# A change to a kernel

A Trainium2 kernel in raw Bass. Each change is traced through the code before it is run; then its result is given, and at the end why.

## The inputs

From the reference program:

~~~python
D_MODEL = 1024
BATCH = 1
SEQ = 1024
DEPTH = 1
CONV_CH = D_MODEL // 2
CONV_WIDTH = 31
N_HEADS = 8
HEAD_DIM = 64
ATTN_WIDTH = N_HEADS * HEAD_DIM
D_FF = ((8 * D_MODEL // 3 + 255) // 256) * 256
Q_BLOCK = 128
EPS = 1e-6
COL_SIZES = (2 * CONV_CH,
             ATTN_WIDTH,
             ATTN_WIDTH,
             ATTN_WIDTH,
             N_HEADS,
             D_MODEL,
             D_MODEL)
IN_COLS = sum(COL_SIZES)
COL_SPLITS = tuple(int(s) for s in np.cumsum(COL_SIZES)[:-1])
CTX_LEN = 256
GRID_W = 64
ATTN_HEADS = 4
ATTN_HEAD_DIM = 64
ATTN_V_DIM = 2 * ATTN_HEAD_DIM
ATTN_QK_W = ATTN_HEADS * 2 * ATTN_HEAD_DIM
ATTN_V_W = ATTN_HEADS * ATTN_V_DIM
CONV_W = 512
CONV_K = 3
MIX_W = ATTN_V_W + CONV_W
PROJ_W = 2 * ATTN_QK_W + ATTN_V_W + 3 * CONV_W
ROPE_BASE = 10000.0
ROT_AXIS = ATTN_HEAD_DIM // 2
N_EXPERTS = 16
CAP_FACTOR = 2
D_EXPERT = 1024
_drawn_inputs = setup_inputs
def setup_inputs(seed=0):
    out = dict(first_inputs(seed))
    for name, value in second_inputs(seed + 1).items():
        if name != "x":
            out[name + "_2"] = value
    return out
def setup_inputs(seed=0):
    import zlib
    import numpy as np
    out = dict(_drawn_inputs(seed))
    spreads = {}
    factors = {'g_conv_ln': 3.253,
     'b_conv_ln': 3.644,
     'g_q': 5.788,
     'g_k': 4.73,
     'norm_post_ffn_2': 4.774,
     'lambda_q1_2': 3.608,
     'lambda_q2_2': 8.0,
     'lambda_k2_2': 8.0,
     'subln_g_2': 5.965}
    for name, (base, spread) in spreads.items():
        noise = np.random.default_rng([zlib.crc32(name.encode()), seed]).standard_normal(out[name].shape)
        drawn = base * np.exp(spread * noise) if base else spread * noise
        out[name] = __import__('jax').numpy.asarray(drawn.astype(out[name].dtype))
    for name, factor in factors.items():
        out[name] = (out[name] * factor).astype(out[name].dtype)
    return out
~~~

## The kernel

This version passes the check below. Parts that the changes do not touch are left out, as marked.

~~~python
from contextlib import ExitStack
import numpy as np
import concourse.bass as bass
from concourse import mybir
ALU = mybir.AluOpType
ACT = mybir.ActivationFunctionType
F32 = mybir.dt.float32
F32R = mybir.dt.float32r
U32 = mybir.dt.uint32
AX = mybir.AxisListType
P = 128
S = 1024
D = 1024
NT = S // P
EPS = 1e-6
NEG = -1e30
KB = 256
CAP = 128
NE = 16
CTX = 256
FF = 2816
NF = FF // P
MISC = 1720
class Queue:
    def __init__(self, engine, sem):
        self.engine, self.sem, self.count, self.seen = engine, sem, 0, {}
    def wait(self, *tickets):
        for t in tickets:
            if t is None:
                continue
            if isinstance(t, list):
                self.wait(*t)
                continue
            sem, value = t
            if self.seen.get(sem.name, 0) < value:
                self.seen[sem.name] = value
                self.engine.wait_ge(sem, value)
    def do(self, fn):
        self.count += 1
        fn(self.engine).then_inc(self.sem, 1)
        return self.sem, self.count
    def run(self, fn):
        fn(self.engine)
class Landing:
    def __init__(self, sem):
        self.sem, self.count = sem, 0
    def dma(self, queue, out, in_):
        self.count += 16
        queue.engine.dma_start(out, in_).then_inc(self.sem, 16)
        return self.sem, self.count
def program(nc, a, out):
    ctx = ExitStack()
    with ctx:
        _program(nc, ctx, a, out)
def _program(nc, ctx, a, out):
    sem = lambda n: ctx.enter_context(nc.semaphore(n))
    pe, dve, act, pool, sp = (
        Queue(e, sem(n)) for e, n in ((nc.tensor, "s_pe"), (nc.vector, "s_dve"), (nc.scalar, "s_act"),
                                      (nc.gpsimd, "s_pool"), (nc.sync, "s_sp")))
    base = (nc.sbuf_base + 31) // 32 * 32
    misc = nc.alloc_sbuf_tensor_at("misc", [P, MISC], F32, offset=base + 201 * 1024)
    cvR = nc.alloc_sbuf_tensor_at("cvr", [P, 32], F32R, offset=base + 201 * 1024 + MISC * 4)
    ps = ctx.enter_context(nc.psum_tensor("ps", [P, 8, 512], F32))
    dram = lambda n, *shape: nc.dram_tensor(n, shape, F32, kind="Internal").ap()
# ... lines 65 to 67 left out
    def land(name):
        if name not in landings:
            landings[name] = Landing(sem("d_" + name))
        return landings[name]
    places = {}
    def view(dtype, kb, shape):
        n = int(np.prod(shape))
        o = int(kb * 1024)
        assert o + 4 * n <= 201 * 1024
        name = f"{'r' if dtype == F32R else 'f'}{o}_{n}"
        if name not in places:
            places[name] = nc.alloc_sbuf_tensor_at(name, [P, n], dtype, offset=base + o)
        v = places[name][:, 0:n]
        if len(shape) == 2:
            v = v.rearrange("p (a b) -> p a b", a=shape[0])
        return v
    reg = lambda kb, *shape: view(F32, kb, shape)
    regR = lambda kb, *shape: view(F32R, kb, shape)
    pair = lambda hi, lo, *shape: (regR(hi, *shape), regR(lo, *shape))
    mpos = [0]
    def m(*shape):
        n = int(np.prod(shape))
        v = misc[:, mpos[0]:mpos[0] + n]
        mpos[0] += n
        assert mpos[0] <= MISC, mpos
        if len(shape) == 2:
            v = v.rearrange("p (a b) -> p a b", a=shape[0])
        return v
    pe_now = lambda: (pe.sem, pe.count)
    everyone = lambda: [(q.sem, q.count) for q in (pe, dve, act, pool) if q.count]
    bfree = [None] * 8
    bnext = [0]
    def bank():
        b = bnext[0] % 8
        bnext[0] += 1
        pe.wait(bfree[b])
        return b
    def mm(o, l, r, start, stop, last):
        fn = lambda e: e.matmul(o, l, r, start=start, stop=stop, skip_group_check=True)
        return pe.do(fn) if last else pe.run(fn)
    def mm3(o, l, r, start, stop, last):
        mm(o, l[0], r[0], start, False, False)
        mm(o, l[0], r[1], False, False, False)
        return mm(o, l[1], r[0], False, stop, last)
    at = lambda p, *idx: (p[0][idx], p[1][idx])
    def tr(o, i, ident_, last):
        fn = lambda e: e.transpose(o, i, ident_)
        return pe.do(fn) if last else pe.run(fn)
    def split(src, dst, waits, free=None):
        hi, lo = dst
        act.wait(*waits)
        act.wait(free)
        t = act.do(lambda e: e.activation(hi, src, ACT.Copy))
        dve.wait(*waits)
        dve.wait(t, free)
        return dve.do(lambda e: e.tensor_tensor(lo, src, hi.bitcast(F32), ALU.subtract))
    def split_psum(src, dst, scale, waits, free=None):
        hi, lo = dst
        act.wait(*waits)
        act.wait(free)
        if scale is None:
            t = act.do(lambda e: e.activation(hi, src, ACT.Copy))
        else:
            t = act.do(lambda e: e.activation(hi, src, ACT.Copy, scale=scale))
        dve.wait(*waits)
        dve.wait(t, free)
        if scale is None:
            return dve.do(lambda e: e.tensor_tensor(lo, src, hi.bitcast(F32), ALU.subtract))
        return dve.do(lambda e: e.scalar_tensor_tensor(out=lo, in0=src, scalar=scale, in1=hi.bitcast(F32),
                                                       op0=ALU.mult, op1=ALU.subtract))
    wparts = regR(169, 3, 2048)
    class Stream:
        def __init__(self, raw, parts, size, name, start=None):
            self.raw, self.parts, self.size, self.name = raw, parts, size, name
            self.specs, self.loaded, self.made, self.used = [], 0, 0, 0
            self.landed, self.ready = {}, {}
            self.raw_free, self.part_free = [start] * len(raw), [start] * len(parts)
            self.free, self.retired, self.where = list(range(len(parts))), [], {}
        def add(self, *specs):
            self.specs += specs
        def load(self):
            while self.loaded < len(self.specs) and self.loaded < self.made + len(self.raw):
                i, r = self.loaded, self.loaded % len(self.raw)
                self.loaded += 1
                sp.wait(self.raw_free[r])
                off = 0
                for c, n, src in self.specs[i]:
                    v = reg(self.raw[r], self.size)[:, off:off + c * n]
                    self.landed[i] = land(f"{self.name}{r}").dma(sp, v.rearrange("p (c n) -> p c n", c=c), src)
                    off += c * n
                assert off <= self.size
        def slot(self, p_):
            if self.parts[p_] in (169, 177, 185) and self.size == 1024 and self.name == "w":
                both = wparts[:, p_, :]
            else:
                both = regR(self.parts[p_], 2 * self.size)
            return both[:, 0:self.size], both[:, self.size:2 * self.size]
        def lend(self, kb, ticket):
            self.parts.append(kb)
            self.part_free.append(ticket)
            self.free.append(len(self.parts) - 1)
        def retire(self, p_):
            self.retired.append(p_)
            self.free = [x for x in self.free if x != p_]
        def make(self, ahead):
            self.load()
            while self.made < len(self.specs) and self.made <= self.used + ahead and self.free:
                i, r, p_ = self.made, self.made % len(self.raw), self.free.pop(0)
                self.where[i] = p_
                n = sum(c * k for c, k, _ in self.specs[i])
                src = reg(self.raw[r], self.size)[:, 0:n]
                dst = tuple(x[:, 0:n] for x in self.slot(p_))
                t = split(src, dst, [self.landed[i]], self.part_free[p_])
                self.ready[i] = t
                self.raw_free[r] = t
                self.made += 1
                self.load()
        def get(self, ahead=3):
            self.make(ahead)
            i = self.used
            self.used += 1
            assert i in self.ready
            pe.wait(self.ready[i])
            out_, off = [], 0
            for c, n, _ in self.specs[i]:
                out_.append(tuple(x[:, off:off + c * n].rearrange("p (c n) -> p c n", c=c)
                                  for x in self.slot(self.where[i])))
                off += c * n
            return self.where[i], out_
        def done(self, slot, ticket):
            self.part_free[slot] = ticket
            if slot not in self.retired:
                self.free.append(slot)
    ident = m(P)
    ones = m(P)
    tri = m(P)
    mask = m(P)
    nhalf = m(64)
    zt = pool.do(lambda e: e.memset(misc[:, 0:MISC], 0.0))
    pool.wait(zt)
    t_ident = pool.do(lambda e: e.affine_select(out=ident, in_=ident, compare_op=ALU.not_equal, fill=1.0, base=0,
                                                pattern=[[-1, P]], channel_multiplier=1))
    t_mask = pool.do(lambda e: e.affine_select(out=mask, in_=mask, compare_op=ALU.is_ge, fill=NEG, base=0,
                                               pattern=[[-1, P]], channel_multiplier=1))
    t_ones = pool.do(lambda e: e.memset(ones, 1.0))
    t_nhalf = pool.do(lambda e: e.memset(nhalf, -0.5))
    pool.wait(t_ones)
    t_tri = pool.do(lambda e: e.affine_select(out=tri, in_=ones, compare_op=ALU.is_ge, fill=0.0, base=0,
                                              pattern=[[1, P]], channel_multiplier=-1))
    consts = [t_ident, t_mask, t_ones, t_nhalf, t_tri]
    x_in = a["x"].rearrange("o s d -> (o s) d")
    xa = lambda i: reg(64 + 4 * i, D)
    xa_t = [land(f"x{i}").dma(sp, xa(i), x_in[i * P:(i + 1) * P, :]) for i in range(8)]
    w_in = a["w_in"][0].rearrange("(c p) n -> p c n", p=P)
    ws = Stream([153, 157, 161], [169, 177, 185], 1024, "w")
    for mt in range(4):
        ws.add([(8, P, w_in[:, :, 512 + mt * P:512 + (mt + 1) * P])], [(8, P, w_in[:, :, mt * P:(mt + 1) * P])])
    ws.add([(8, 8, w_in[:, :, 2560:2568])])
    ws.load()
    rows_a = reg(104, P)
    rows_b = reg(104.5, P)
    crow = reg(105, P)
    colsA = m(56)
    colsB = m(124)
    bfb = m(8)
    gqk = m(2)
    L = land("rows")
    vec = lambda v: v.rearrange("o (c p) -> (o c) p", p=P)
    ra = 0
    where = {}
    for name in ("g_mix", "g_ffn", "norm_pre_mix_2", "norm_pre_ffn_2", "b_dw", "g_conv_ln", "b_conv_ln"):
        v = vec(a[name])
        where[name] = ra
        L.dma(act, rows_a[ra:ra + v.shape[0], :], v)
        ra += v.shape[0]
    where["conv_w"] = ra
    L.dma(act, rows_a[ra:ra + 12, :], a["conv_w_2"].rearrange("o w (c p) -> (o w c) p", p=P))
    ra += 12
    assert ra == 56
    L.dma(act, crow[0:8, :], a["c_2"].rearrange("o (c p) -> (o c) p", p=P))
    L.dma(act, crow[8:16, :], a["c_ctx_2"].rearrange("(c p) -> c p", p=P))
    t_rows = L.dma(act, rows_b[0:124, :], a["w_dw"].rearrange("o w (c p) -> (o w c) p", p=P))
    act.wait(zt)
    L = land("small")
    L.dma(act, bfb, a["b_forget"].to_broadcast([P, 8]))
    L.dma(act, gqk[0:64, 0:1], a["g_q"].rearrange("o d -> d o"))
    t_small = L.dma(act, gqk[0:64, 1:2], a["g_k"].rearrange("o d -> d o"))
    dve.wait(zt)
    t_g1 = dve.do(lambda e: e.memset(gqk[64:66, :], 1.0))
    dve.wait(t_small)
    t_gq = dve.do(lambda e: e.tensor_scalar(gqk[0:64, 0:1], gqk[0:64, 0:1], 0.125, None, ALU.mult))
    ss4 = m(8, 4)
    ss = m(8)
    inv = m(8)
    def rms_inv(n0, n1, size, waits):
        dve.wait(*waits)
        t = dve.do(lambda e: e.tensor_scalar(ss[:, n0:n1], ss[:, n0:n1], 1.0 / size, EPS, ALU.mult, ALU.add))
        pool.wait(t, t_nhalf)
        return pool.do(lambda e: e.tensor_tensor(inv[:, n0:n1], ss[:, n0:n1], nhalf[:, 0:n1 - n0], ALU.pow))
    def xhat(src, scratch, i0, i1, t_inv):
        dve.wait(t_inv)
        for i in range(i0, i1):
            t = dve.do(lambda e: e.tensor_scalar(scratch(i), src(i), inv[:, i:i + 1], None, ALU.mult))
        return t
    t_ss = []
    for i in range(8):
        act.wait(xa_t[i], t_ss[i - 2] if i > 1 else None)
        t_ss.append(act.do(lambda e: e.activation(reg(96 + 4 * (i % 2), D), xa(i), ACT.Square,
                                                  accum_out=ss[:, i:i + 1])))
    x_hat = []
    for i0 in (0, 4):
        t_inv = rms_inv(i0, i0 + 4, 1024.0, t_ss[i0:i0 + 4])
        x_hat.append(xhat(xa, xa, i0, i0 + 4, t_inv))
    pe.wait(t_rows, *consts)
    act.wait(t_rows)
    b = bank()
    tr(ps[:, b, 0:56], rows_a[0:56, :], ident[0:56, 0:56], False)
    tr(ps[:, b, 64:188], rows_b[0:124, :], ident[0:124, 0:124], False)
    t = tr(ps[:, b, 192:208], crow[0:16, :], ident[0:16, 0:16], True)
    dve.wait(t)
    dve.do(lambda e: e.tensor_copy(colsA, ps[:, b, 0:56]))
    t_cols = dve.do(lambda e: e.tensor_copy(colsB, ps[:, b, 64:188]))
    cf = m(8, 2)
    act.wait(t_cols)
    t = act.do(lambda e: e.activation(cf.rearrange("p k r -> p r k"),
                                      ps[:, b, 192:208].rearrange("p (r k) -> p r k", r=2), ACT.Silu))
    bfree[b] = t
    cv = cvR[:, 0:32].rearrange("p (k r) -> p k r", r=4)
    act.wait(t)
    t = act.do(lambda e: e.activation(cv[:, :, 0:2], cf, ACT.Copy))
    dve.wait(t)
    t_cv = dve.do(lambda e: e.tensor_tensor(cv[:, :, 2:4], cf, cv[:, :, 0:2].bitcast(F32), ALU.subtract))
    col = lambda name, i: colsA[:, where[name] + i:where[name] + i + 1]
    act.wait(t_cols, t_gq, t_g1)
    def turned(scratch, dst, i0, i1, gains, biases, temps, t_xh, dst_free, gain_t=None):
        done, late = [], []
        def low():
            k, v, d, t_hi = late.pop()
            dve.wait(t_hi)
            temps[k][1] = dve.do(lambda e: e.tensor_tensor(d[1], v, d[0].bitcast(F32), ALU.subtract))
            done.append(temps[k][1])
        pe.wait(t_xh)
        n = (i1 - i0) * P
        for f in range(8):
            b = bank()
            for i in range(i0, i1):
                t = tr(ps[:, b, (i - i0) * P:(i - i0 + 1) * P], scratch(i)[:, f * P:(f + 1) * P], ident, i == i1 - 1)
            d = at(dst, slice(None), f, slice(i0 * P, i1 * P))
            if biases is None:
                bfree[b] = split_psum(ps[:, b, 0:n], d, gains(f), [t, gain_t], dst_free)
                done.append(bfree[b])
            else:
                k = f % len(temps)
                v = temps[k][0][:, 0:n]
                dve.wait(t, gain_t, temps[k][1])
                t = dve.do(lambda e: e.tensor_scalar(v, ps[:, b, 0:n], gains(f), biases(f), ALU.mult, ALU.add))
                bfree[b] = t
                act.wait(t, dst_free)
                t_hi = act.do(lambda e: e.activation(d[0], v, ACT.Copy))
                if late:
                    low()
                late.append((k, v, d, t_hi))
                dve.wait(dst_free)
        if late:
            low()
        return done
    HT = pair(0, 32, 8, 1024)
    HT_done = []
    for i0 in (0, 4):
        if i0:
            ws.make(2)
        t_xh = x_hat[i0 // 4]
        HT_done.append(turned(xa, HT, i0, i0 + 4, lambda f: col("g_mix", f), None, None, t_xh, None))
    xa_last = pe_now()
    zero = reg(113, D)
    t = pool.do(lambda e: e.memset(zero, 0.0))
    pool.wait(t)
    lz = land("ffz")
    for i in range(NT):
        t_ffz = lz.dma(pool, ff_dram[i * P:(i + 1) * P, :], zero)
    CA = reg(121, 4, 1024)
    CO = reg(137, 4, 1024)
    t_glu = []
    for mt in range(4):
        c = CA[:, mt, :]
        s, (wg,) = ws.get()
        for hf in range(2):
            pe.wait(HT_done[hf])
            h_ = slice(hf * 512, (hf + 1) * 512)
            b = bank()
            for k in range(8):
                t = mm3(ps[:, b, :], at(wg, slice(None), k), at(HT, slice(None), k, h_), k == 0, k == 7, k == 7)
            act.wait(t)
            t1 = act.do(lambda e: e.activation(c[:, h_], ps[:, b, :], ACT.Sigmoid))
            bfree[b] = t1
        ws.done(s, t)
        s, (wa,) = ws.get()
        for hf in range(2):
            h_ = slice(hf * 512, (hf + 1) * 512)
            b = bank()
            for k in range(8):
                t = mm3(ps[:, b, :], at(wa, slice(None), k), at(HT, slice(None), k, h_), k == 0, k == 7, k == 7)
            dve.wait(t1, t)
            t2 = dve.do(lambda e: e.tensor_tensor(c[:, h_], ps[:, b, :], c[:, h_], ALU.mult))
            bfree[b] = t2
            t_glu.append(t2)
        ws.done(s, t)
    conv = {"n": 0, "t": [None] * 4}
    def conv_steps(n):
        for _ in range(n):
            k = conv["n"]
            if k >= 124:
                return
            conv["n"] += 1
            tap, ct = k // 4, k % 4
            w, sh = 30 - tap, tap
            wc = colsB[:, w * 4 + ct:w * 4 + ct + 1]
            if tap == 0:
                dve.wait(*t_glu)
                t = dve.do(lambda e: e.tensor_scalar(CO[:, ct, :], CA[:, ct, :], wc, col("b_dw", ct), ALU.mult,
                                                     ALU.add))
            else:
                dve.wait(conv["t"][ct])
                t = dve.do(lambda e: e.scalar_tensor_tensor(out=CO[:, ct, sh:], in0=CA[:, ct, 0:S - sh], scalar=wc,
                                                            in1=CO[:, ct, sh:], op0=ALU.mult, op1=ALU.add))
            conv["t"][ct] = t
    zf, zb, lf, Lp, cc, ncc = m(64), m(64), m(64), m(8, 8), m(8, 8), m(8, 8)
    s, (wf,) = ws.get()
    pe.wait(*HT_done)
    fgT = reg(105, 1024)
    for hf in range(2):
        b = bank()
        for k in range(8):
            t = mm3(ps[0:8, b, :], at(wf, slice(None), k), at(HT, slice(None), k, slice(hf * 512, hf * 512 + 512)),
                    k == 0, k == 7, k == 7)
        act.wait(t)
        bfree[b] = t_fg = act.do(lambda e: e.copy(fgT[0:8, hf * 512:(hf + 1) * 512], ps[0:8, b, :]))
    ws.done(s, t)
    pe.wait(t_fg)
    b = bank()
    for i in range(NT):
        t = tr(ps[:, b, i * 8:i * 8 + 8], fgT[0:8, i * P:(i + 1) * P], ident[0:8, 0:8], i == 7)
    dve.wait(t, t_small)
    t = dve.do(lambda e: e.tensor_tensor(zf.rearrange("p (a b) -> p a b", a=8),
                                         ps[:, b, 0:64].rearrange("p (a b) -> p a b", a=8),
                                         bfb.rearrange("p (o b) -> p o b", o=1).to_broadcast([P, 8, 8]), ALU.add))
    bfree[b] = t
    dve.wait(t)
    t = dve.do(lambda e: e.tensor_scalar(zb, zf, -1.0, None, ALU.mult))
    dve.wait(t)
    t = dve.do(lambda e: e.tensor_tensor(zb, zb, zf, ALU.max))
    act.wait(t)
    t = act.do(lambda e: e.activation(zb, zb, ACT.Exp, scale=-1.0))
    act.wait(t)
    t = act.do(lambda e: e.activation(zb, zb, ACT.Ln, bias=1.0))
    dve.wait(t)
    t = dve.do(lambda e: e.scalar_tensor_tensor(out=lf, in0=zf, scalar=0.0, in1=zb, op0=ALU.min, op1=ALU.subtract))
    dve.wait(t)
    for i in range(1, 8):
        t = dve.do(lambda e: e.tensor_tensor(Lp[:, i, :], Lp[:, i - 1, :], lf[:, (i - 1) * 8:i * 8], ALU.add))
        dve.wait(t)
    t_lp = t
    QT = reg(64, 2, 1024)
    KT = reg(72, 2, 1024)
    VV = reg(80, 8, P)
    QK = [reg(84 + 1.03125 * j, 4, 66) for j in range(2)]
    SQ = [reg(86.0625 + 1 * j, 256) for j in range(2)]
    OM = [reg(88.0625, P), m(P)]
    PB = [reg(89 + 4 * j, 1024) for j in range(2)]
    PT = [reg(97 + 4 * j, 8, P) for j in range(2)]
    OT = reg(105, 4, 1024)
    st4 = [m(4), m(4)]
    iv4 = [m(4), m(4)]
    nmax = [m(1), m(1)]
    rsum = [m(1), m(1)]
    rinv = [m(1), m(1)]
    pool.wait(xa_last)
    for j in range(2):
        pool.do(lambda e: e.memset(QK[j][:, 0:2, 64:65], 1.0))
        t_aug = pool.do(lambda e: e.memset(QK[j][:, 2:4, 65:66], 1.0))
    qk_free = [None, None]
    sq_rd = [None, None]
    att_done = [xa_last]
    OT_done = []
    pb_free, pt_free, om_free = [None, None], [None, None], [None, None]
    for g in range(4):
        for q in range(3):
            ws.add([(8, P, w_in[:, :, 1024 + q * 512 + g * P:1024 + q * 512 + (g + 1) * P])])
    ws.load()
    def cumulate():
        pe.wait(t_lp)
        b = bank()
        mm(ps[:, b, 0:64], ones, Lp.rearrange("p a b -> p (a b)"), True, False, False)
        t = mm(ps[:, b, 0:64], tri, lf, False, True, True)
        dve.wait(t)
        dve.do(lambda e: e.tensor_copy(cc.rearrange("p a b -> p (a b)"), ps[:, b, 0:64]))
        t_cc = dve.do(lambda e: e.tensor_scalar(ncc.rearrange("p a b -> p (a b)"), ps[:, b, 0:64], -1.0, None,
                                                ALU.mult))
        bfree[b] = t_cc
        pool.wait(t_cc)
    def project(g):
        slots = [ws.get(2 - q)[0] for q in range(3)]
        assert sorted(slots) == [0, 1, 2]
        w = lambda k: (wparts[:, :, k * P:(k + 1) * P], wparts[:, :, 1024 + k * P:1024 + (k + 1) * P])
        seg = dict(enumerate(slots))
        tt = []
        for i in range(NT):
            b = bank()
            for k in range(8):
                t = mm3(ps[:, b, 0:384], at(HT, slice(None), k, slice(i * P, (i + 1) * P)), w(k), k == 0, k == 7,
                        k == 7)
            if i == NT - 1:
                for s_ in range(3):
                    ws.done(s_, t)
            if g == 0 and i == 0:
                cumulate()
            j = i % 2
            if i >= 2:
                turn_qk(*tt[i - 2])
            pq, pk, pv_ = (ps[:, b, seg[q] * P:(seg[q] + 1) * P] for q in range(3))
            act.wait(t, sq_rd[j], xa_last)
            act.do(lambda e: e.activation(SQ[j][:, 0:P], pq, ACT.Square))
            t1 = act.do(lambda e: e.activation(SQ[j][:, P:2 * P], pk, ACT.Square))
            act.wait(*att_done)
            tv = act.do(lambda e: e.copy(VV[:, i, :], pv_))
            dve.wait(t1)
            t2 = dve.do(lambda e: e.tensor_reduce(st4[j], SQ[j].rearrange("p (h d) -> p h d", h=4), AX.X, ALU.add))
            sq_rd[j] = t2
            dve.wait(t2)
            t2 = dve.do(lambda e: e.tensor_scalar(st4[j], st4[j], 1.0 / 64, EPS, ALU.mult, ALU.add))
            pool.wait(t2)
            t3 = pool.do(lambda e: e.tensor_tensor(iv4[j], st4[j], nhalf[:, 0:4], ALU.pow))
            pool.wait(qk_free[j], t_aug)
            hs = lambda x: x[:, i, 2 * g:2 * g + 2].rearrange("p (h o) -> p h o", o=1)
            pool.do(lambda e: e.tensor_copy(QK[j][:, 0:2, 65:66], hs(cc)))
            t4 = pool.do(lambda e: e.tensor_copy(QK[j][:, 2:4, 64:65], hs(ncc)))
            dve.wait(t3, qk_free[j], tv)
            for q, src in ((0, pq), (1, pk)):
                t5 = dve.do(lambda e: e.tensor_tensor(
                    QK[j][:, 2 * q:2 * q + 2, 0:64], src.rearrange("p (h d) -> p h d", h=2),
                    iv4[j][:, 2 * q:2 * q + 2].rearrange("p (h o) -> p h o", o=1).to_broadcast([P, 2, 64]),
                    ALU.mult))
            bfree[b] = [t5, tv]
# ... lines 511 to 514 left out
    def turn_qk(i, j, t4, t5, tv):
# ... lines 516 to 522 left out
        act.wait(t, *att_done)
        act.do(lambda e: e.activation(QT[0:66, :, sl], v[:, 0:2, :], ACT.Copy, scale=gqk[0:66, 0:1]))
        ta = act.do(lambda e: e.activation(KT[0:66, :, sl], v[:, 2:4, :], ACT.Copy, scale=gqk[0:66, 1:2]))
        bfree[b] = ta
        return [ta, tv]
    def attention(g, ready):
# ... lines 529 to 531 left out
        def qk(u):
            i, h = units[u]
            kw = (i + 1) * P
            b0 = 0 if u % 2 == 0 else 2
            pe.wait(bfree[b0], bfree[b0 + 1])
            for c0 in range(0, kw, 512):
# ... lines 538 to 551 left out
        def turn_p(u):
# ... lines 553 to 556 left out
            for c0 in range(0, i + 1, 4):
# ... lines 558 to 560 left out
                for c in range(n):
                    t = tr(ps[:, b, c * P:(c + 1) * P], PB[j][:, (c0 + c) * P:(c0 + c + 1) * P], ident, c == n - 1)
                q = act if c0 == 0 else dve
                q.wait(t, pt_free[j])
                o, i_ = PT[j][:, c0:c0 + n, :].rearrange("p a b -> p (a b)"), ps[:, b, 0:n * P]
                bfree[b] = (act.do(lambda e: e.copy(o, i_)) if c0 == 0 else
                            dve.do(lambda e: e.tensor_copy(o, i_)))
                ts.append(bfree[b])
# ... lines 569 to 586 left out
        def turn_o(i):
            pe.wait(st[("o", i)], bfree[7])
            t = tr(ps[:, 7, 0:P], OM[om[i]], ident, True)
            om_free[om[i]] = t
            act.wait(t, t_ffz)
            bfree[7] = act.do(lambda e: e.copy(OT[:, g, i * P:(i + 1) * P], ps[:, 7, 0:P]))
            OT_done.append(bfree[7])
# ... lines 594 to 613 left out
    GA = reg(64, 8, 1024)
# ... lines 615 to 618 left out
    for mt in range(8):
        cs = slice(mt * P, (mt + 1) * P)
        ws.add([(8, P, w_in[:, :, 3592 + mt * P:3592 + (mt + 1) * P])],
               [(4, P, wco[:, :, cs]), (4, P, wao[:, :, cs])])
    ws.load()
    rs = reg(96, 1024)
    CN = (lambda ct: view(F32R, 100 if ct == 0 else 193 + 4 * (ct - 1) if ct < 3 else 165, [1024]),
# ... lines 626 to 668 left out
    def ln_apply():
        for c in range(4):
            OS_done.append(split(OT[:, c, :], (OTh[:, c, :], OTl[:, c, :]), [*OT_done, ln["last"]]))
        for ct, hf, v, tm in t_cn:
            act.wait(tm)
            t = act.do(lambda e: e.activation(v, v, ACT.Silu, bias=col("b_conv_ln", ct), scale=col("g_conv_ln", ct)))
            h_ = slice(hf * 512, (hf + 1) * 512)
            CN_done.append(split(v, (CN[0](ct)[:, h_], CN[1](ct)[:, h_]), [t, att1_last]))
# ... lines 677 to 736 left out
    X = reg(105, 8, 1024)
    pool.wait(merge_last)
    X_in = [land(f"xr{i}").dma(pool, X[:, i, :], x_in[i * P:(i + 1) * P, :]) for i in range(8)]
    MS = pair(0, 32, 8, 1024)
# ... lines 741 to 747 left out
    def residual(q, i, b, waits, square):
        qs = slice(q * 256, (q + 1) * 256)
        dve.wait(*waits)
        bfree[b] = dve.do(lambda e: e.tensor_tensor(X[:, i, qs], ps[:, b, 0:256], X[:, i, qs], ALU.add))
        if square:
            act.wait(bfree[b], jk_t[i % 2])
            jk_t[i % 2] = act.do(lambda e: e.activation(jk[i % 2], X[:, i, qs], ACT.Square,
                                                        accum_out=ss4[:, i, q:q + 1]))
            return jk_t[i % 2]
    jk, jk_t = [reg(165, 256), reg(166, 256)], [None, None]
    X_t = {}
    for q in range(4):
        s0, (w0,) = ws.get()
        s1, (w1,) = ws.get()
        for i in range(NT):
            b = bank()
            for k in range(8):
                if q == 0 and i == 0:
                    pe.wait(MS_done[k])
                w = at(w0, slice(None), k) if k < 4 else at(w1, slice(None), k - 4)
                t = mm3(ps[:, b, 0:256], at(MS, slice(None), k, slice(i * P, (i + 1) * P)), w, k == 0, k == 7,
                        k == 7)
# ... lines 770 to 775 left out
    def norm_start(scratch, free):
        out_ = []
        for i0 in (0, 4):
            for i in range(i0, i0 + 4):
                dve.wait(X_t[i])
            t = dve.do(lambda e: e.tensor_reduce(ss[:, i0:i0 + 4], ss4[:, i0:i0 + 4, :], AX.X, ALU.add))
            t_inv = rms_inv(i0, i0 + 4, 1024.0, [t])
            dve.wait(free)
            out_.append(xhat(lambda i: X[:, i, :], scratch, i0, i0 + 4, t_inv))
        return out_
# ... lines 786 to 811 left out
    for ct in range(4):
        for o in (2048, 2560, 1536):
            ws.add([(8, P, w2[:, :, o + ct * P:o + (ct + 1) * P])])
    ws.load()
    H2 = pair(0, 32, 8, 1024)
    scr = lambda i: reg(64 + 4 * i, D)
# ... lines 818 to 829 left out
    def ada():
# ... lines 831 to 837 left out
        b = an[1]
        pe.wait(t_cv)
        for k in range(4 * hf_, 4 * hf_ + 4):
            w = at(w0, slice(None), k - 4 * hf_)
            mm(ps[0:4, b, 0:256], cv[:, k, 0:4], w[0], k == 0, False, False)
            t = mm(ps[0:2, b, 0:256], cv[:, k, 0:2], w[1], False, k == 7, k in (3, 7))
        ws.done(s0, t)
        if hf_ == 0:
# ... lines 846 to 848 left out
        bfree[b] = t
# ... lines 850 to 859 left out
    XC = pair(137, 145, 8, CTX)
# ... lines 861 to 885 left out
        bfree[b] = t
        dve.wait(t)
        def gain(dst, name, c0):
            g0 = colsA[:, where[name]:where[name] + 8]
            return dve.do(lambda e: e.scalar_tensor_tensor(out=dst, in0=modT[:, c0:c0 + 8], scalar=1.0, in1=g0,
                                                           op0=ALU.add, op1=ALU.mult))
# ... lines 892 to 906 left out
    def turn_context():
        tmps = [[reg(104, 256), arow_free], [reg(168, 256), None]]
        late_["XC"] = turned(lambda i: xc[i], XC, 0, 2, lambda f: mgc[:, f:f + 1], lambda f: shift(32, f), tmps,
                             late_["s"], late_["s"], late_["mg"])
    for gi, fs in enumerate(groups):
        A = [pair(slots6[j], slots6[j] + 4, 1024) for j in range(len(fs))]
# ... lines 913 to 916 left out
        for fi, f in enumerate(fs):
            s0, (wg,) = ws.get()
            vs = []
            for hf in range(2):
# ... lines 921 to 927 left out
                act.wait(t, v[1])
                t1 = act.do(lambda e: e.activation(v[0], ps[:, b, :], ACT.Silu))
                bfree[b] = t1
                vs.append((v, t1, h_))
# ... lines 932 to 952 left out
        for q in range(4):
# ... lines 954 to 956 left out
            for i in range(NT):
                b = bank()
                for f in range(nf):
                    w = at(w0, slice(None), f) if f < 3 else at(w1, slice(None), f - 3)
                    t = mm3(ps[:, b, 0:256], (A[f][0][:, i * P:(i + 1) * P], A[f][1][:, i * P:(i + 1) * P]), w,
                            f == 0, f == nf - 1, f == nf - 1)
                if i == NT - 1:
                    ws.done(s0, t)
                    ws.done(s1, t)
                X_t[i] = residual(q, i, b, [t, X_t[i] if gi == 0 and q == 0 else None], last)
                if i == NT - 1:
                    ws.make(3)
# ... lines 969 to 987 left out
        bfree[b] = act.do(lambda e: e.copy(K2c[:, mt, :], ps[:, b, 0:CTX]))
        kc_done.append(bfree[b])
    for q in range(2):
        s0, (w0,) = ws.get()
        s1, (w1,) = ws.get()
        for i in range(2):
            b = bank()
            for k in range(8):
                w = at(w0, slice(None), k) if k < 4 else at(w1, slice(None), k - 4)
                t = mm3(ps[:, b, 0:256], at(XC, slice(None), k, slice(i * P, (i + 1) * P)), w, k == 0, k == 7, k == 7)
            act.wait(t)
# ... lines 999 to 1003 left out
    XN = pair(0, 32, 8, 1024)
# ... lines 1005 to 1015 left out
    COS = reg(137, 1024)
    SIN = reg(141, 1024)
    QR = [reg(96 + 2 * j, 512) for j in range(4)]
# ... lines 1019 to 1028 left out
    def rope(j, t1, d, h_):
        pe.wait(t1, t_cs)
        b = bank()
        t = mm(ps[:, b, :], rot, QR[j], True, True, True)
        dve.wait(t, t_cs, t_x3)
        t2 = dve.do(lambda e: e.tensor_tensor(d, ps[:, b, :], SIN[:, h_], ALU.mult))
        bfree[b] = t2
        t3 = dve.do(lambda e: e.tensor_tensor(QR[j], QR[j], COS[:, h_], ALU.mult))
        dve.wait(t2, t3)
        t4 = dve.do(lambda e: e.tensor_tensor(d, d, QR[j], ALU.add))
        qr_free[j] = t4
        QK2_done.append(t4)
    for dst in (Q2, K2):
        for mt in range(4):
            s, (w,) = ws.get()
            for hf in range(2):
# ... lines 1045 to 1051 left out
                act.wait(t, qr_free[j])
                sc_ = 0.125 if dst is Q2 else 1.0
                t1 = act.do(lambda e: e.activation(QR[j], ps[:, b, :], ACT.Copy, scale=sc_))
                bfree[b] = t1
                if pend:
# ... lines 1057 to 1060 left out
    for q in range(2):
        s0, (w0,) = ws.get()
        s1, (w1,) = ws.get()
        for i in range(8):
            b = bank()
            for k in range(8):
                w = at(w0, slice(None), k) if k < 4 else at(w1, slice(None), k - 4)
                t = mm3(ps[:, b, 0:256], at(XN, slice(None), k, slice(i * P, (i + 1) * P)), w, k == 0, k == 7, k == 7)
            if pend:
# ... lines 1070 to 1075 left out
    stacks = [dict(Q=[regR(o, 1024), regR(o + 4, 1024)], K=[regR(o + 8, 1280), regR(o + 13, 1280)],
                   L=regR(o + 18, 1280)) for o in (80, 137)]
    lo_half, hi_half = slice(0, 64), slice(64, 128)
    def build(h, free, maps=(0, 1)):
        sk = stacks[h % 2]
        out_ = []
        for mp in maps:
            own, other = ((lo_half, hi_half), (hi_half, lo_half))[mp]
            q_, qs, ks, kl = Q2[own, h, :], sk["Q"][mp], sk["K"][mp], sk["L"]
            act.wait(free, QK2_done, kc_done)
            t1 = act.do(lambda e: e.activation(qs[own, :], q_, ACT.Copy))
            dve.wait(t1)
            out_.append(dve.do(lambda e: e.tensor_tensor(qs[other, :], q_, qs[own, :].bitcast(F32), ALU.subtract)))
            for k_, c in ((K2[own, h, :], slice(0, 1024)), (K2c[own, h, :], slice(1024, 1280))):
                t1 = act.do(lambda e: e.activation(ks[own, c], k_, ACT.Copy))
                dve.wait(t1)
                out_.append(dve.do(lambda e: e.tensor_tensor(kl[own, c], k_, ks[own, c].bitcast(F32),
                                                             ALU.subtract)))
                out_.append(act.do(lambda e: e.activation(ks[other, c], k_, ACT.Copy)))
        return out_
    SK_done = {0: build(0, None)}
    CV = lambda ct: reg(137 + 4 * ct, 1024)
# ... lines 1098 to 1100 left out
    for ct in range(4):
# ... lines 1102 to 1104 left out
        for n_ in range(3):
            s, (w,) = ws.get()
            for hf in range(2):
# ... lines 1108 to 1116 left out
                elif n_ == 1:
                    dve.wait(t, t4s[hf])
                    bfree[b] = dve.do(lambda e: e.tensor_tensor(u[:, h_], ps[:, b, :], u[:, h_], ALU.mult))
                    t5s.append(bfree[b])
                else:
                    ps_.append((b, t, h_))
            ws.done(s, t)
# ... lines 1124 to 1141 left out
    MX = pair(0, 32, 8, 1024)
    PA = [[reg(160 + 10 * j, 1280), reg(165 + 10 * j, 1280)] for j in range(3)]
# ... lines 1144 to 1157 left out
    for i, nm in enumerate(("lambda_q1_2", "lambda_k1_2", "lambda_q2_2", "lambda_k2_2")):
        t_sg = gsl.dma(pool, lams[:, i * 64:(i + 1) * 64], a[nm].to_broadcast([P, 64]))
    dve.wait(t_sg)
    t_sg = dve.do(lambda e: e.tensor_scalar(subg[:, 1:2], subg[:, 0:1], 0.8, None, ALU.mult))
# ... lines 1162 to 1167 left out
    dve.wait(t1)
    t1 = dve.do(lambda e: e.tensor_tensor(lamc[:, 4:5], lamc[:, 3:4], lamc[:, 2:3], ALU.subtract))
    dve.wait(t1)
    t_lam = dve.do(lambda e: e.tensor_scalar(lamc[:, 5:6], lamc[:, 4:5], -0.2, None, ALU.add))
    nlam = lamc[:, 5:6]
    MXc_done = []
    Xt = lambda i: reg(80 + 4 * i, D) if i < 4 else reg(137 + 4 * (i - 4), D)
    G1, G2 = reg(96, D), reg(125, D)
    X3_in = []
    def x3_back(i0, i1, free):
        pool.wait(free)
        for i in range(i0, i1):
            X3_in.append(land(f"xr{i}").dma(pool, Xt(i), x3_dram[i * P:(i + 1) * P, :]))
    def mod_row(dst, chunk, norm, tmp, free, name):
        pool.wait(*free)
        lg = land(name)
        cs = slice(chunk * D, (chunk + 1) * D)
        lg.dma(pool, dst, mod_dram[0:1, cs].to_broadcast([P, D]))
        lg.dma(pool, tmp[0], mod_dram[2:3, cs].to_broadcast([P, D]))
        lg.dma(pool, tmp[1], a["b_ada_2"][:, cs].to_broadcast([P, D]))
        t = lg.dma(pool, tmp[2], a[norm].to_broadcast([P, D]))
        def combined():
            dve.wait(t)
            t1 = dve.do(lambda e: e.tensor_tensor(dst, dst, tmp[0], ALU.add))
            dve.wait(t1)
            t1 = dve.do(lambda e: e.tensor_tensor(dst, dst, tmp[1], ALU.add))
            dve.wait(t1)
            return dve.do(lambda e: e.tensor_tensor(dst, dst, tmp[2], ALU.mult))
# ... lines 1196 to 1216 left out
    def expo(u, mp):
        j, b0 = u % 3, 3 * mp
        sv, t1 = st[("x", u, mp)]
        act.wait(t1, p_free[j], w_idle)
        t2 = act.do(lambda e: e.activation(PA[j][mp], sv, ACT.Exp, bias=m8[j][mp], accum_out=s8[j][mp]))
        bfree[b0] = bfree[b0 + 1] = bfree[b0 + 2] = t2
        st[("e", u, mp)] = t2
    def combine(u):
        j = u % 3
        r_, s_ = r8[j], s8[j]
        dve.wait(st[("e", u, 0)], st[("e", u, 1)], t_lam)
        t1 = dve.do(lambda e: e.reciprocal(r_[1], s_[1]))
        st[("r", u)] = dve.do(lambda e: e.reciprocal(r_[0], s_[0]))
        dve.wait(t1)
        t1 = dve.do(lambda e: e.tensor_scalar(r_[1], r_[1], s_[0], nlam, ALU.mult, ALU.mult))
        dve.wait(t1)
        st[u] = dve.do(lambda e: e.scalar_tensor_tensor(out=PA[j][0], in0=PA[j][1], scalar=r_[1],
                                                        in1=PA[j][0], op0=ALU.mult, op1=ALU.add))
    tb67 = [0]
    def bank67():
        b = 6 + tb67[0] % 2
        tb67[0] += 1
        pe.wait(bfree[b])
        return b
    def turn_p2(u, groups_):
        j = u % 2
        pe.wait(st[u])
        for c0 in groups_:
            n = min(4, 10 - c0)
            b = bank67()
            for c in range(n):
                t = tr(ps[:, b, c * P:(c + 1) * P], PA[u % 3][0][:, (c0 + c) * P:(c0 + c + 1) * P], ident, c == n - 1)
            o = PTa[j][:, c0:c0 + n, :] if c0 < 8 else PTb[j]
            o, i_ = o.rearrange("p a b -> p (a b)"), ps[:, b, 0:n * P]
            act.wait(t, pt2_free[j], SK_done[0])
# ... lines 1252 to 1254 left out
    def pv2(u):
# ... lines 1256 to 1258 left out
        for c in range(10):
            pe.wait(st[("t", u, c // 4 * 4)])
            v_ = V2[:, c, h * P:(h + 1) * P] if c < 8 else V2c[:, c - 8, h * P:(h + 1) * P]
            w_ = PTa[j][:, c, :] if c < 8 else PTb[j][:, c - 8, :]
            t = mm(ps[:, b, 0:P], w_, v_, c == 0, c == 9, c == 9)
        pt2_free[j] = t
        act.wait(t, st[("r", u)], om2_free[j])
        bfree[b] = act.do(lambda e: e.activation(OM2[j], ps[:, b, 0:P], ACT.Copy, scale=r8[u % 3][0]))
        act.wait(bfree[b], sq_free[0])
        t1 = act.do(lambda e: e.activation(SQ2, OM2[j], ACT.Square, accum_out=sub_ss[j]))
# ... lines 1269 to 1276 left out
    def fin2(u):
        h, i = units[u]
        j = u % 2
        b = bank67()
        pe.wait(st[("m", u)])
        t = tr(ps[:, b, 0:P], OM2[j], ident, True)
        om2_free[j] = t
        bfree[b] = split_psum(ps[:, b, 0:P], at(MX, slice(None), h, slice(i * P, (i + 1) * P)), subg[:, 1:2],
                              [t, t_sg])
        MXa_done.append(bfree[b])
# ... lines 1287 to 1292 left out
    for u in range(nu + 3):
# ... lines 1294 to 1320 left out
        if u == 3 * NT + 5:
            t_G1 = g1_rest()
            wo.raw_free = [t_G1] * 5
            wo.load()
    att2_last = pe_now()
    x3_back(4, 8, att2_last)
# ... lines 1327 to 1343 left out
    def x4_norm(i):
        t_inv = rms_inv(i, i + 1, 1024.0, [X4_t[i]])
        dve.wait(t_inv, wo_ready, wo2_last if i > 4 else None)
        t = dve.do(lambda e: e.tensor_scalar(scr4(i), Xt(i), inv[:, i:i + 1], None, ALU.mult))
        pool.wait(t)
        X4h_t.append(t)
        lst.dma(pool, xh_dram[i * P:(i + 1) * P, :], scr4(i))
    wo2_last = None
    for i in range(NT):
# ... lines 1353 to 1360 left out
        v = ps[:, b0:b0 + 2, :].rearrange("p a b -> p (a b)")
        act.wait(t, att2_last, X4_t[i - 2] if i > 1 else None)
        t1 = act.do(lambda e: e.activation(junk[j], v, ACT.Square, accum_out=mst[j][:, 0:1]))
        dve.wait(t1)
# ... lines 1365 to 1370 left out
        bfree[b0] = bfree[b0 + 1] = t2
# ... lines 1372 to 1376 left out
        if i == NT - 1:
            wo2_last = pe_now()
        for k in (i - 2,) if i < NT - 1 else range(i - 2, NT):
            if k >= 0:
                x4_norm(k)
    XM = reg(0, 8, 1024)
    XM_done = []
    t_xhd = (lst.sem, lst.count)
    for i0 in (0, 4):
        pe.wait(X4h_t[i0:i0 + 4])
        for f in range(8):
# ... lines 1388 to 1391 left out
            if f % 2:
                act.wait(t, wo2_last)
                bfree[b] = act.do(lambda e: e.activation(d, ps[:, b, :], ACT.Identity, bias=shift(16, f),
                                                         scale=mg2[:, f:f + 1]))
            else:
                dve.wait(t, wo2_last)
                bfree[b] = dve.do(lambda e: e.tensor_scalar(d, ps[:, b, :], mg2[:, f:f + 1], shift(16, f), ALU.mult,
# ... lines 1399 to 1403 left out
    for e_ in range(NE):
        for nm in ("w_gate_2", "w_up_2", "w_down_2"):
            w = a[nm][0, e_].rearrange("(c p) n -> p c n", p=P)
            for q in range(2):
                for k in (0, 4):
                    es.add([(4, 512, w[:, k:k + 4, q * 512:(q + 1) * 512])])
    es.load()
    lgT = reg(64, 1024)
    affT, w1_ = reg(105, 512), reg(107, 512)
# ... lines 1413 to 1417 left out
    AB = reg(76.5, 64)
# ... lines 1419 to 1429 left out
        bfree[b] = act.do(lambda e: e.copy(lgT[0:NE, hf * 512:(hf + 1) * 512], ps[0:NE, b, :]))
# ... lines 1431 to 1437 left out
    lg8 = lg.rearrange("p a (h e) -> p (a h) e", h=2)
    bc = lambda x: x.rearrange("p (a o) -> p a o", o=1).to_broadcast([P, 8, NE])
    dve.wait(t, scr4_last, t_xhd)
    t = dve.do(lambda e: e.tensor_reduce(mx8, v, AX.X, ALU.max))
    dve.wait(t)
    t = dve.do(lambda e: e.tensor_tensor(lg8, v, bc(mx8), ALU.subtract))
    bfree[b_l] = t
    act.wait(t)
# ... lines 1446 to 1458 left out
    bfree[b] = t
# ... lines 1460 to 1476 left out
    bfree[b] = t
# ... lines 1478 to 1484 left out
    t_gT = dve.do(lambda e: e.tensor_tensor(gT, A_, B_, ALU.max))
    t1 = dve.do(lambda e: e.tensor_tensor(dif, Ai, Bi, ALU.subtract))
    dve.wait(t1)
    t1 = dve.do(lambda e: e.tensor_scalar(dif, dif, -512.0, None, ALU.add))
# ... lines 1489 to 1492 left out
    bfree[b] = t
# ... lines 1494 to 1497 left out
    XS = [reg(96 + 4 * j, D) for j in range(2)]
    XST = [pair(48 + 8 * j, 52 + 8 * j, 8, P) for j in range(2)]
    HIT = [pair(64 + 8 * j, 68 + 8 * j, 8, P) for j in range(2)]
    HID = [reg(105 + 4 * j, D) for j in range(2)]
    YS = [reg(113 + 4 * j, D) for j in range(3)]
# ... lines 1503 to 1507 left out
    def gather(e_):
        j = e_ % 2
        pool.wait(t_iT, t_xhd, xs_free[j], wo2_last)
        lg_ = land(f"xs{j}")
        lg_.count += 16
        pool.engine.indirect_dma_start(
            XS[j], None, xh_dram, bass.IndirectOffsetOnAxis(ap=iT[:, e_:e_ + 1], axis=0),
            bounds_check=S - 1).then_inc(lg_.sem, 16)
        xs_t[e_] = (lg_.sem, lg_.count)
# ... lines 1517 to 1544 left out
    for e_ in range(NE):
# ... lines 1546 to 1548 left out
        for n_ in range(4):
# ... lines 1550 to 1557 left out
            if n_ < 2:
                h_ = HID[j][:, n_ * 512:(n_ + 1) * 512]
                act.wait(t, route_last)
                t1 = act.do(lambda e: e.activation(h_, ps[:, b, :], ACT.Silu))
                bfree[b] = t1
                bs[n_] = t1
            else:
                h_ = HID[j][:, (n_ - 2) * 512:(n_ - 1) * 512]
                dve.wait(bs[n_ - 2], t)
# ... lines 1567 to 1586 left out
        for q in range(2):
# ... lines 1588 to 1596 left out
            act.wait(t, ys_t[jy], t_gT, route_last)
            bfree[b] = act.do(lambda e: e.activation(o, ps[:, b, :], ACT.Copy, scale=gT[:, e_:e_ + 1]))
            ty.append(bfree[b])
        down_t[e_] = t
# ... lines 1601 to 1609 left out
    for i in range(NT):
        f_ = reg(4 * i, D)
        sp.wait(sc_last[0], pe_last)
        tf = land(f"f{i}").dma(sp, f_, ff_dram[i * P:(i + 1) * P, :])
        act.wait(tf, pe_last, jk_t[i % 2])
        jk2 = reg(32 + 4 * (i % 2), D)
# ... lines 1616 to 1623 left out
        t_out = lo.dma(act, out2[i * P:(i + 1) * P, :], f_)
    sp.wait(t_out)
_INS = ["x", "g_mix", "w_in", "b_forget", "w_dw", "b_dw", "g_conv_ln", "b_conv_ln", "w_conv_out", "g_q", "g_k",
        "w_attn_out", "w_out", "g_ffn", "w_ffn_in", "w_ffn_out", "c_2", "ctx_2", "c_ctx_2", "w_ada_2", "b_ada_2",
        "norm_pre_mix_2", "norm_post_mix_2", "norm_pre_ffn_2", "norm_post_ffn_2", "w_in_2", "conv_w_2",
        "lambda_q1_2", "lambda_k1_2", "lambda_q2_2", "lambda_k2_2", "subln_g_2", "w_out_2", "w_router_2",
        "w_gate_2", "w_up_2", "w_down_2"]
def _tables():
    f = np.float32
    row = np.repeat(np.arange(16, dtype=f), 64)
    colv = np.tile(np.arange(64, dtype=f), 16)
# ... lines 1635 to 1645 left out
def kernel(**inputs):
# ... lines 1647 to 1652 left out
    for name, v in every.items():
        v = np.ascontiguousarray(v)
        arrays[f"in_{name}_dram"] = v
        args[name] = nc.dram_tensor(f"in_{name}_dram", v.shape, mybir.dt.from_np(v.dtype), kind="ExternalInput").ap()
    o = nc.dram_tensor("out_0_dram", (1, S, D), F32, kind="ExternalOutput").ap()
# ... lines 1658 to 1661 left out
~~~

## The check

Each version is built for the chip and then run in the instruction-level simulator with its race detector on. The run must end, and the outputs must be finite and agree with the reference within bounds. A version can fail by a data race, a semaphore race, a deadlock, NaN or inf, wrong values, a read of memory that it has not written, or a refusal by the build. The simulator fills memory that was never written with NaN and refuses most reads of bytes that still belong to an earlier tile. The race detector takes semaphore waits and drains, with what follows from them, as order. Queue order serves between TensorE's matmuls and transposes, except in the row-tile case below; on another engine it does not order a compute instruction's write after an earlier compute instruction's read, whatever the distance. It also counts as data races, when nothing orders them, two engines on one PSUM bank and 32-partition quadrant, reads included; two matmuls from different row tiles of one tiling mode into one bank and quadrant; and two Pool instructions in which different Q7 cores both read or both write the same 16 partitions, the cores being counted from each operand's start partition. A wait on an engine's compute instruction covers its earlier compute instructions. Most reads of SBUF or PSUM bytes last written under another tensor's name are refused, padding included.

## Change 1, to the kernel above

~~~diff
--- before.py
+++ after.py
@@ -223,7 +223,6 @@
     for mt in range(4):
         ws.add([(8, P, w_in[:, :, 512 + mt * P:512 + (mt + 1) * P])], [(8, P, w_in[:, :, mt * P:(mt + 1) * P])])
     ws.add([(8, 8, w_in[:, :, 2560:2568])])
-    ws.load()
     rows_a = reg(104, P)
     rows_b = reg(104.5, P)
     crow = reg(105, P)
@@ -238,20 +237,21 @@
     for name in ("g_mix", "g_ffn", "norm_pre_mix_2", "norm_pre_ffn_2", "b_dw", "g_conv_ln", "b_conv_ln"):
         v = vec(a[name])
         where[name] = ra
-        L.dma(act, rows_a[ra:ra + v.shape[0], :], v)
+        L.dma(sp, rows_a[ra:ra + v.shape[0], :], v)
         ra += v.shape[0]
     where["conv_w"] = ra
-    L.dma(act, rows_a[ra:ra + 12, :], a["conv_w_2"].rearrange("o w (c p) -> (o w c) p", p=P))
+    L.dma(sp, rows_a[ra:ra + 12, :], a["conv_w_2"].rearrange("o w (c p) -> (o w c) p", p=P))
     ra += 12
     assert ra == 56
-    L.dma(act, crow[0:8, :], a["c_2"].rearrange("o (c p) -> (o c) p", p=P))
-    L.dma(act, crow[8:16, :], a["c_ctx_2"].rearrange("(c p) -> c p", p=P))
-    t_rows = L.dma(act, rows_b[0:124, :], a["w_dw"].rearrange("o w (c p) -> (o w c) p", p=P))
-    act.wait(zt)
+    L.dma(sp, crow[0:8, :], a["c_2"].rearrange("o (c p) -> (o c) p", p=P))
+    L.dma(sp, crow[8:16, :], a["c_ctx_2"].rearrange("(c p) -> c p", p=P))
+    t_rows = L.dma(sp, rows_b[0:124, :], a["w_dw"].rearrange("o w (c p) -> (o w c) p", p=P))
+    ws.load()
+    sp.wait(zt)
     L = land("small")
-    L.dma(act, bfb, a["b_forget"].to_broadcast([P, 8]))
-    L.dma(act, gqk[0:64, 0:1], a["g_q"].rearrange("o d -> d o"))
-    t_small = L.dma(act, gqk[0:64, 1:2], a["g_k"].rearrange("o d -> d o"))
+    L.dma(sp, bfb, a["b_forget"].to_broadcast([P, 8]))
+    L.dma(sp, gqk[0:64, 0:1], a["g_q"].rearrange("o d -> d o"))
+    t_small = L.dma(sp, gqk[0:64, 1:2], a["g_k"].rearrange("o d -> d o"))
     dve.wait(zt)
     t_g1 = dve.do(lambda e: e.memset(gqk[64:66, :], 1.0))
     dve.wait(t_small)
@@ -271,7 +271,7 @@
         return t
     t_ss = []
     for i in range(8):
-        act.wait(xa_t[i], t_ss[i - 2] if i > 1 else None)
+        act.wait(zt, xa_t[i], t_ss[i - 2] if i > 1 else None)
         t_ss.append(act.do(lambda e: e.activation(reg(96 + 4 * (i % 2), D), xa(i), ACT.Square,
                                                   accum_out=ss[:, i:i + 1])))
     x_hat = []
@@ -288,15 +288,8 @@
     dve.do(lambda e: e.tensor_copy(colsA, ps[:, b, 0:56]))
     t_cols = dve.do(lambda e: e.tensor_copy(colsB, ps[:, b, 64:188]))
     cf = m(8, 2)
-    act.wait(t_cols)
-    t = act.do(lambda e: e.activation(cf.rearrange("p k r -> p r k"),
-                                      ps[:, b, 192:208].rearrange("p (r k) -> p r k", r=2), ACT.Silu))
-    bfree[b] = t
-    cv = cvR[:, 0:32].rearrange("p (k r) -> p k r", r=4)
-    act.wait(t)
-    t = act.do(lambda e: e.activation(cv[:, :, 0:2], cf, ACT.Copy))
-    dve.wait(t)
-    t_cv = dve.do(lambda e: e.tensor_tensor(cv[:, :, 2:4], cf, cv[:, :, 0:2].bitcast(F32), ALU.subtract))
+    bfree[b] = t_cf = dve.do(lambda e: e.tensor_copy(cf.rearrange("p k r -> p r k"),
+                                                     ps[:, b, 192:208].rearrange("p (r k) -> p r k", r=2)))
     col = lambda name, i: colsA[:, where[name] + i:where[name] + i + 1]
     act.wait(t_cols, t_gq, t_g1)
     def turned(scratch, dst, i0, i1, gains, biases, temps, t_xh, dst_free, gain_t=None):
@@ -391,6 +384,13 @@
                 t = dve.do(lambda e: e.scalar_tensor_tensor(out=CO[:, ct, sh:], in0=CA[:, ct, 0:S - sh], scalar=wc,
                                                             in1=CO[:, ct, sh:], op0=ALU.mult, op1=ALU.add))
             conv["t"][ct] = t
+    act.wait(t_cf)
+    t = act.do(lambda e: e.activation(cf, cf, ACT.Silu))
+    cv = cvR[:, 0:32].rearrange("p (k r) -> p k r", r=4)
+    act.wait(t)
+    t = act.do(lambda e: e.activation(cv[:, :, 0:2], cf, ACT.Copy))
+    dve.wait(t)
+    t_cv = dve.do(lambda e: e.tensor_tensor(cv[:, :, 2:4], cf, cv[:, :, 0:2].bitcast(F32), ALU.subtract))
     zf, zb, lf, Lp, cc, ncc = m(64), m(64), m(64), m(8, 8), m(8, 8), m(8, 8)
     s, (wf,) = ws.get()
     pe.wait(*HT_done)
~~~

### Trace

1. The hunks, in order.
- Hunk 1: the first `ws.load()` leaves its place after `ws.add`; SP queue, `d_w0`..`d_w2`, raw slots at 153, 157, 161 KiB.
- Hunk 2: the eleven "rows" DMAs (`rows_a`, `crow`, `rows_b`, semaphore `d_rows`) and three "small" DMAs (`bfb`, `gqk`, `d_small`) move from ACT to SP; `ws.load()` follows `t_rows`; `act.wait(zt)` becomes `sp.wait(zt)`.
- Hunk 3: `zt` joins the ACT wait before each Square into `ss`.
- Hunk 4: the ACT Silu out of `ps[:, b, 192:208]` and the `cv` split are removed; a DVE `tensor_copy` from PSUM into `cf` gives `t_cf` and `bfree[b]`.
- Hunk 5: Silu in place on `cf`, the Copy into `cv[:, :, 0:2]` and the subtract into `cv[:, :, 2:4]` are issued after the GLU loop.

2. SP's program. Eight x loads, eleven rows DMAs, three weight loads (`loaded < made + 3`, specs 0, 1, 2; `raw_free` is `None`, so no wait), `sp.wait(zt)`, three small DMAs, then waits from `make`. `zt` is `(s_pool, 1)`, Pool's first instruction, which waits on nothing. No cycle can form there. All moved DMAs are fp32 to fp32 without cast or accumulate; the Trainium skill, "DMA: Bandwidth & Descriptors", puts SP and ACT on the same HWDGE path for plain copies, so the broadcast source of `bfb` and the `"o d -> d o"` sources are as legal from SP as from ACT.

3. Semaphore counts. `d_rows`: 7 + 1 + 2 + 1 = 11 DMAs, `t_rows` = 176, the full total; `pe.wait(t_rows, ...)` and `act.wait(t_rows)` cannot be met by a partial count. `d_small`: 3 DMAs, `t_small` = 48, the full total. `d_w0`: spec 0 gives 16; spec 3 is issued after `sp.wait(self.raw_free[0])`, the split of spec 0, which waited for 16. For these specs one DMA per slot is in flight, so these counts are unambiguous.

4. Writes into `misc` after the memset. Do the small DMAs race with `zt`? `bfb` and `gqk` are in `misc`; `sp.wait(zt)` precedes them, which closes it. The rows DMAs come before that wait, but `rows_a` (104 KiB), `rows_b` (104.5) and `crow` (105) lie below `misc` at 201 KiB. The Square scratch covers 96 to 104 KiB, ending exactly where `rows_a` begins. The removed `act.wait(zt)` also ordered ACT's `accum_out=ss[:, i:i + 1]` after the memset; hunk 3 restores it at i = 0, and `seen` drops the repeats for i = 1..7.

5. Bank 0 in hunk 4. This is the first `bank()`, so b = 0. PE writes columns 0:56, 64:188, 192:208; the last transpose carries `t`, and `dve.wait(t)` precedes all three DVE copies. ACT no longer reads the bank, so only DVE does. `bfree[0] = t_cf` is DVE's third copy, and a wait on it covers the two earlier ones. `turned(…, 0, 4)` takes banks 1..7, then bank 0 at f = 7, where `bank()` runs `pe.wait(bfree[0])`. The bank is released correctly.

6. The new copy's operands. Output `cf` as `p r k` is [128, 2, 8] with steps 1 and 2; input is [128, 2, 8] fp32 from PSUM, one PSUM input, partitions from dim 0. DVE may read PSUM at element alignment and write strided SBUF. `cf` is in `misc`; `dve.wait(zt)` earlier orders the write after the memset. Neighbours on DVE: the `colsB` copy before it writes other columns of `misc`; the `split` subtracts after it touch `HT` and `wparts`. `m(8, 2)` keeps its position, so no offset in `misc` moves.

7. Waits lost with the removed block. `act.wait(t_cols)`: still issued by `act.wait(t_cols, t_gq, t_g1)`. `act.wait(t)` on ACT's own Silu ordered all eight Squares and is gone. `dve.wait(t)` on ACT's Copy is gone too; it gave DVE knowledge of those Squares and of `t_cols`.

8. Does DVE still read `colsA` after its own write? In `split_psum` at f = 0, ACT's Copy with `scale=col("g_mix", 0)` follows `act.wait(t_cols, ...)`. DVE's `scalar_tensor_tensor` with the same scalar runs after `dve.wait(t, free)` on that ACT Copy, which followed `t_cols`. The order holds through ACT. `colsB` and `col("b_dw", ct)` in `conv_steps` come later on DVE and inherit it.

9. The Squares. They read `xa(i)`, write 96..104 KiB and `ss`. `rms_inv` has DVE wait `t_ss[0:4]` and `t_ss[4:8]` before the second `xhat` finishes, so DVE already knows all eight. ACT waits `t_cols`, a DVE instruction issued after those waits, so ACT is ordered after its own Squares by that chain. `QT`, `PB`, `PT` writes later on ACT are therefore still behind them.

10. Reuse of the rows region. `fgT = reg(105, 1024)` overwrites `crow`; `zero` at 113 KiB is outside it. ACT's copy into `fgT` waits on a matmul ticket later than the transposes that read `crow`, and a wait on PE covers its earlier instructions. Hunk 5 reads `cf` in SBUF, not `crow` or PSUM, so the delay does not expose it.

11. Hunk 5. `act.wait(t_cf)` orders the Silu after DVE's write. The Silu reads and writes the same contiguous `cf` elements, [128, 8, 2] in `misc`. `act.wait(t)` orders the Copy after it; the Copy writes `cv[:, :, 0:2]` as float32r in `cvR`. `dve.wait(t)` on the Copy covers the Silu as well, and the subtract reads `cf` and `cv[:, :, 0:2]`, both written, both starting at partition 0. Between `t_cf` and the Silu nothing writes `cf`: the printed `m()` users are disjoint. Values are Silu of the same transposed numbers, in the same `p k r` layout.

12. Neighbours and readers. On ACT the block sits between the last Sigmoid and the `fgT` copies; none touch `cf` or `cvR`. On DVE it follows the last GLU multiply. It waits only on tickets already issued, so no cycle appears. `cv` and `t_cv` are used in `ada`, defined far later: `pe.wait(t_cv)` precedes its matmuls. Part of `ada` is left out. The rebinding of `t` is harmless: the `wf` section assigns `t` in its loop before `act.wait(t)` and `ws.done(s, t)`.

13. Timing dependence. DVE's `dve.wait(t_small)` now waits behind SP's larger loads, and ACT's `act.wait(..., t_gq, ...)` with it; SP's small DMAs need only `zt`. SP's next wait, `raw_free[0]`, comes after them in program order, so DVE is never waiting on a DMA that is stuck behind DVE.

14. Weighing. No unordered access, partial semaphore count, cycle or changed value was found. The riskiest new accesses are the in-place Silu on `cf`, closed by `act.wait(t_cf)`, and ACT's accumulation into `ss`, closed by the added `zt` in `act.wait(zt, xa_t[i], ...)`. The forecast is that the version passes.

Verdict before the run: it passes the check (chance of passing: 90 in 100).

### Result

The version passed the check.

## Why change 1 passed

A near version failed with a data race:

~~~text
RaceCondition: Single-core race (core 0)
WRITE(misc_49) without proper synchronization with prior op WRITE(misc_49) which is Pool instruction #5, but this WRITE is only synchronized with Pool instructions through #4.
Prior Instruction I-52 :  PL Memset out=[dt.float32@misc_49_set:[[1720, 128], [1, 1720]]] mode=Const constant=0  update:S[s_pool]++1
Current Instruction I-110 : ACT Activation wait:S[d_x0]>=16 out=[dt.float32@f98304_1024_109_set:[[1024, 128], [1, 1024]], dt.float32@misc_49_set+798:[[1720, 128], [1, 1]]] in=[dt.float32@f65536_1024_64_set:[[1024, 128], [1, 1024]], 0, 1, 0] func=ActivationFunctionType.Square  update:S[s_act]++1
~~~

From that version to this one:

~~~diff
--- before.py
+++ after.py
@@ -272,5 +272,5 @@
     t_ss = []
     for i in range(8):
-        act.wait(xa_t[i], t_ss[i - 2] if i > 1 else None)
+        act.wait(zt, xa_t[i], t_ss[i - 2] if i > 1 else None)
         t_ss.append(act.do(lambda e: e.activation(reg(96 + 4 * (i % 2), D), xa(i), ACT.Square,
                                                   accum_out=ss[:, i:i + 1])))
~~~

The weak place was ACT's first write into `misc`. Pool's `memset(misc[:, 0:MISC], 0.0)` (ticket `zt`) covers `ss`, and each Square writes `accum_out=ss[:, i:i + 1]`. In the original kernel the `act.wait(zt)` ahead of the "small" DMAs ordered both those DMAs and the Squares. The change turns it into `sp.wait(zt)`, which holds SP only. `act.wait(zt, xa_t[i], ...)` restores the order for ACT.

The near version lacks that `zt`, and the message names the pair. I-52 is the memset over all 1720 columns. I-110 is the Square for i = 0: it reads `f65536_1024` (`xa(0)`, 64 KiB), waits on `d_x0>=16` alone and writes `misc_49_set+798`. Column 798 is `ss[:, 0]`: 4 × 128 + 64 + 56 + 124 + 8 + 2 + 32. `d_x0` does not carry `zt`, because SP issues the x loads before `sp.wait(zt)`.

The deciding rule is the message's: two writes by different engines to the same bytes need a semaphore order. The Trainium skill, "Trainium Architecture — The Big Picture", agrees that engines synchronize only through semaphores. A memset landing late would zero a sum of squares on a chip (not run).

The moved Silu is held by `act.wait(t_cf)`, and bank 0 by `bfree[b] = t_cf`.

The trace in hindsight. Step 4 decided it: it saw that the removed `act.wait(zt)` also guarded `accum_out=ss[:, i:i + 1]` and that the added `zt` restores the order, which is the pair the near version's message names. Step 2 is false in "Pool's first instruction": the message counts the memset as Pool instruction #5. It is the first printed `pool.do`, so the ticket `(s_pool, 1)` and the finding of no cycle stand. The counts 176 and 48 and bank 0 at f = 7 recount correctly. Step 12 rested on `ada`, which is partly left out; the pass settles that doubt for the simulator only.

To carry over. When DMAs move to another queue and take a wait with them, list every later instruction on the old engine that the wait also ordered, side outputs such as `accum_out` into a memset region included, and find each a wait of its own or a chain that carries the ticket.
